# A change to a kernel

A Trainium2 kernel in raw Bass. Each change is traced through the code before it is run; then its result is given, and at the end why.

## The inputs

From the reference program:

~~~python
D_MODEL = 1024
BATCH = 1
SEQ = 512
DEPTH = 1
SSM_WIDTH = 512
SSM_GROUP = 16
SSM_GROUPS = SSM_WIDTH // SSM_GROUP
SSM_STATE = 64
DT_MIN = 1e-3
DT_MAX = 1e-1
N_HEADS = 8
HEAD_DIM = 64
ATTN_WIDTH = N_HEADS * HEAD_DIM
IDX_HEADS = 8
IDX_DIM = 64
TOPK_MAX = 256
Q_BLOCK = 128
N_EXPERTS = 64
TOP_K = 8
N_GROUPS = 8
TOPK_GROUPS = 4
EXPERT_DIM = 256
SHARED_DIM = 256
ROUTED_SCALE = 2.5
DISPATCH_BLOCK = 128
EPS = 1e-6
IN_SPLIT_SIZES = (SSM_WIDTH, ATTN_WIDTH, HEAD_DIM, HEAD_DIM, IDX_HEADS * IDX_DIM, IDX_DIM, IDX_HEADS, D_MODEL, D_MODEL)
IN_WIDTH = SSM_WIDTH + ATTN_WIDTH + 2 * HEAD_DIM + IDX_HEADS * IDX_DIM + IDX_DIM + IDX_HEADS + 2 * D_MODEL
kernel_name = "hybrid_s5_dsa_moe_adaln_block"
~~~

The reference program's inputs, by name, type and shape:

~~~text
x: float32 [1, 512, 1024]
c: float32 [1, 1024]
w_ada: float32 [1, 1024, 6144]
b_ada: float32 [1, 6144]
norm1_g: float32 [1, 1024]
w_in: float32 [1, 1024, 3784]
ssm_lambda_re: float32 [1, 32, 64]
ssm_lambda_im: float32 [1, 32, 64]
ssm_log_dt: float32 [1, 32]
ssm_b_re: float32 [1, 32, 64, 16]
ssm_b_im: float32 [1, 32, 64, 16]
ssm_c_re: float32 [1, 32, 16, 64]
ssm_c_im: float32 [1, 32, 16, 64]
ssm_d: float32 [1, 512]
ssm_w_glu: float32 [1, 512, 512]
ssm_b_glu: float32 [1, 512]
w_proj_ssm: float32 [1, 512, 1024]
w_proj_attn: float32 [1, 512, 1024]
w_out: float32 [1, 1024, 1024]
norm2_g: float32 [1, 1024]
w_router: float32 [1, 1024, 64]
router_bias: float32 [1, 64]
w_exp_gate: float32 [1, 64, 1024, 256]
w_exp_up: float32 [1, 64, 1024, 256]
w_exp_down: float32 [1, 64, 256, 1024]
w_sh_gate: float32 [1, 1024, 256]
w_sh_up: float32 [1, 1024, 256]
w_sh_down: float32 [1, 256, 1024]
norm_f_g: float32 [1024]
~~~

## The kernel

This version passes the check below. Parts that the changes do not touch are left out, as marked.

~~~python
import math
from contextlib import ExitStack
import concourse.bass as bass
from concourse import mybir
F32 = mybir.dt.float32
I32 = mybir.dt.int32
BF16 = mybir.dt.bfloat16
ALU = mybir.AluOpType
ACT = mybir.ActivationFunctionType
AX = mybir.AxisListType
P = 128
SEQ, DM = 512, 1024
TT, KD = SEQ // P, DM // P
# ... lines 14 to 24 left out
MASKED, TAKEN, LIM = -1.0e30, -3.0e38, -2.0e38
# ... lines 26 to 45 left out
def passes_in_order():
# ... lines 47 to 49 left out
    for kind in ORDER_OF_PASSES:
# ... lines 51 to 58 left out
        elif kind == "H":
# ... lines 60 to 77 left out
    column = {r: c for c, r in enumerate(ranks)}
# ... lines 79 to 84 left out
LOAD_OF = {j: n for n, j in enumerate(LOADS)}
FIRST_PASS, LAST_PASS = {}, {}
for _p, _units in enumerate(PASSES):
# ... lines 88 to 101 left out
BLOCK = {g: n for n, g in enumerate((i, s) for i in range(TT) for s in range(i + 1))}
def groups_in_order():
# ... lines 104 to 129 left out
    o += [(n, d) for d in range(4) for n in ("pa", "ps")]
    o += [("ga", d) for d in range(4, 8)]
    o += [(n, d) for d in range(4, 8) for n in ("pa", "ps")]
# ... lines 133 to 137 left out
BY_VECTOR = {"idx", "cT", "K", "mod", "ada", "v1", "v2", "lg", "xT", "lt", "ps", "pa", "out", "cn", "ids", "gP", "pos", "cnt"}
ORDER = {g: n for n, g in enumerate(groups_in_order())}
# ... lines 140 to 144 left out
def stream_items():
    o = [("A", n) for n in range(4)] + [("ssm", 0), ("misc", 0), ("qi", 0), ("gs", 0), ("q", 0), ("ga", 0), ("glu", 0), ("gs", 1)]
    o += [("pp", 0), ("pp", 1), ("ga", 1), ("out", 0), ("out", 1), ("sh", 0), ("shd", 0)]
    return o
ITEMS = {g: n for n, g in enumerate(stream_items())}
# ... lines 150 to 155 left out
LAST_USE.update({(_n, _h): (_n if _n != "pp" else "ps", 4 * _h + 3) for _n in ("gs", "ga", "pp") for _h in range(2)})
DMAS = {"misc": 3, "pp": 2, "sh": 2, ("A", 3): 2}
def a3(ap, n):
    return ap.rearrange("p (a b) -> p a b", a=n)
def build(nc, a, out):
    U2D = nc.dram_tensor("u2_rows", (SEQ, DM), F32, kind="Internal").ap()
    YD = nc.dram_tensor("expert_rows", (SEQ * EK, DM), F32, kind="Internal").ap()
    OVD = nc.dram_tensor("more_blocks", (MAXOV + 1, 4), I32, kind="Internal").ap()
    UD = nc.dram_tensor("u_ssm_rows", (SEQ, SW), F32, kind="Internal").ap()
    MODD = nc.dram_tensor("modulation_rows", (2, 2 * DM), F32, kind="Internal").ap()
    ctx = ExitStack()
    with ctx:
        def sb(name, shape, dt=F32):
            return ctx.enter_context(nc.sbuf_tensor(name, shape, dt))
# ... lines 170 to 172 left out
        H = sb("H", [P, TT, DM])
        ADA = sb("ADA", [P, 7 * DM])
        GATE2 = ADA[:, 6 * DM:7 * DM]
        uTs = sb("uTs", [P, KD * SEQ])
        uT = a3(uTs[:, :], KD)
        XT = sb("XT", [P, TT * DM])
# ... lines 179 to 181 left out
        UB = sb("UB", [P, 4096])
        ut4 = a3(UB[:, :], TT)
# ... lines 184 to 186 left out
        apart = [ADA[:, 0:2048], XT[:, 2048:4096]]
        scT64 = ADA[0:NE, 1024:1536]
        u2t4 = a3(XT[:, :], TT)
        kT = sb("kT", [P, SEQ])
        kiT = sb("kiT", [P, SEQ])
        vw = sb("vw", [P, TT, 72])
        GB = sb("GB", [P, DM])
        ident = sb("ident", [P, P])
        ones = sb("ones", [P, P])
        lower = sb("lower", [P, P])
        iota = sb("iota", [P, SEQ + HALF])
        sm = sb("sm", [P, 432])
        csil, c_in = sm[:, 0:8], sm[:, 8:16]
        ssq, rstd = sm[:, 16:20], sm[:, 20:24]
# ... lines 201 to 206 stand in the diff
        minus = sm[0:4, 428:432]
        tokp, tokt = sm[:, 192:196], sm[:, 276:280]
        pp1 = sm[:, 197:198]
        top8 = sm[:, 200:208]
        dsk = sm[0:GH, 208:240]
        rank_of = sm[0:NE, 300:300 + NE]
        junk1, junkp = sm[:, 240:241], sm[:, 242:243]
        kd = sm[0:GH, 300:428]
        score = sb("score", [P, 1152])
        sc_of = {1: score[:, 0:256], 2: score[:, 256:640], 3: score[:, 640:1152]}
        K16s = ADA[:, 5 * DM:6 * DM]
        K16 = K16s[64:64 + GH, :]
        uperm = K16s[0:NC, :]
        lamn = K16s[0:G, 0:256]
# ... lines 221 to 227 left out
        BAb, W2b = [BA, GATE2], [W2, ADA[:, 3 * DM:4 * DM]]
# ... lines 229 to 233 left out
        Hw = H[:].rearrange("p t d -> p (t d)")
# ... lines 235 to 244 left out
        max_rows = [GB[:, 512 * n:512 * (n + 1)] for n in range(2)]
        yaT = a3(work[:, 4352:6400], 4)
        sab = a3(work[:, 6400:8448], 4)
        tmpv = work[:, 8448:8960]
        sgb2 = a3(work[:, 8960:11008], 4)
        part_of_w = [Hw[:, 0:2048], Hw[:, 2048:4096], work[:, 0:2048], work[:, 2048:4096]]
        mod_sum = XT[:, 2048:4096]
        tmp2 = ADA[:, 0:512]
        wshd = [[GB[:, 0:512], kiT[:, :]], [GB[:, 512:1024], score[:, 0:512]]]
        sgb = a3(ADA[:, 0:2048], 4)
        ps = [ctx.enter_context(nc.psum_tensor(f"ps{b}", [P, 512], F32)) for b in range(8)]
        S = {}
        for n in """x_in c_in norm_in lam_in ct_in bt_in dt_in dsk_in bglu_in bias_in consts
                c_silu dt_exp angles sines squares u_tile ada_sum ada_row mod_sum x_again ada_out ada_in pool_turn u_perm inverse root empties ov_em b_ok ba_ok ca_ok w2_ok phase_args phases zeros place_ok shd_in shd_done shd_out sums_ok scan_zero g1_in rstd_ok modulation u_ok_v u_ok_s gates_ok toeplitz
                u_rows u_chunks rotated relu_done causal dist max_zero minus_ok mask_ok prob av_done y_att y2_ok mixed h_out
                u2_tile u2_rows masks chosen ranked weighed ids_ok slots
# ... lines 261 to 267 stand in the diff
        gathered = [ctx.enter_context(nc.semaphore(f"gathered{n}")) for n in range(2)]
        b_in = [ctx.enter_context(nc.semaphore(f"b_in{n}")) for n in range(3)]
        mod_in = [ctx.enter_context(nc.semaphore(f"modulation_in{n}")) for n in range(4)]
        rows_in = [ctx.enter_context(nc.semaphore(f"rows_in{n}")) for n in range(SLOTS + 1)]
        s_in = [ctx.enter_context(nc.semaphore(f"stream_in{s}")) for s in range(APART + 1)]
        gu_in = [ctx.enter_context(nc.semaphore(f"expert_gate_up_in{s}")) for s in range(SLOTS)]
        dn_in = [ctx.enter_context(nc.semaphore(f"expert_down_in{s}")) for s in range(SLOTS)]
        def bank(g):
            return ps[ORDER[g] % NB]
        def done(eng, g):
            eng.wait_ge(S["group_done"], ORDER[g] + 1)
            return bank(g)
        def taken(eng, g):
            v, n = TAKEN_OUT[g]
            eng.wait_ge(S["out_vector" if v else "out_scalar"], n)
# ... lines 283 to 292 left out
        def unused(eng, g):
            if g[0] == "A":
# ... lines 295 to 319 left out
        tok8 = sm[:, 284:288]
        ids = kT[0:1, 256:256 + NE].bitcast(I32)
        part_row = [sm[:, 280 + n:281 + n] for n in range(2)]
        part_place = [sm[:, 288 + n:289 + n] for n in range(2)]
# ... lines 324 to 342 left out
        idf = scr[:, 1312:1376]
        gT = ADA[0:NE, 1024:1536]
        ovrow = kT[0:1, 0:4 * (MAXOV + 2)].bitcast(I32)
        ovi = kT[:, 320:324].bitcast(I32)
        assert (MAXOV + 1) % 8 == 0 and 4 * (MAXOV + 2) <= 256
        OVG = (MAXOV + 1) // 4
        shared = [scr[:, 512:1024], scr[:, 0:512]]
        tmpd = scr[:, 1376:1888]
        SHD = [(t, n) for n in range(2) for t in range(TT)]
        def added(eng, p):
            if p >= 0:
                eng.wait_ge(y_added[p % 2], 16 * (p // 2 + 1))
        token_rows = YD.rearrange("(t p k) d -> t p (k d)", p=P, k=EK)
        PAIR = 2 * DM
# ... lines 357 to 363 stand in the diff
        home_in = [h for n, r in enumerate(slots_by_end)
                   for h in ((gu_in[r], 32 * n_loads[r]), (dn_in[r], 16 * n_loads[r]), (rows_in[n], 0))] + [(rows_in[SLOTS], 0)]
        row_in = {g: home_in[n] for n, g in enumerate(read_order)}
        def rows_arrived(eng, t, q):
            sem, before = row_in[t, q]
            eng.wait_ge(sem, before + 16)
        FURTHER = slots_by_end[SLOTS - 2:]
        block = ctx.enter_context(nc.Block())
        def reduce_angle(E, link, ang, n, t):
            link(E.tensor_scalar(n, ang, 1.0 / TWO_PI, MAGIC, ALU.mult, ALU.add))
            link(E.tensor_scalar(n, n, MAGIC, None, ALU.subtract))
            for c in (C1, C2, C3):
                link(E.tensor_scalar(t, n, c, None, ALU.mult))
                link(E.tensor_tensor(ang, ang, t, ALU.subtract))
# ... lines 378 to 384 left out
        def _(sp):
            def load(g):
# ... lines 387 to 397 left out
                if k == "A":
# ... lines 399 to 409 left out
                elif k == "pp":
                    for j, w in enumerate(("w_proj_ssm", "w_proj_attn")):
# ... lines 412 to 415 left out
                elif k == "sh":
                    for j, w in enumerate(("w_sh_gate", "w_sh_up")):
# ... lines 418 to 420 left out
            def rows_of_part(part):
# ... lines 422 to 425 left out
                for half in range(2):
                    c0 = DM * (2 * part + half)
                    to = GATE2 if c0 == 5 * DM else ADA[:, c0:c0 + DM]
                    sp.dma_start(to, MODD[part - 1:part, DM * half:DM * (half + 1)].broadcast_to((P, DM))).then_inc(S["ada_in"], 16)
            def state_tables():
                for dst, pair in ((B1, ("ssm_b_re", "ssm_b_im")), (B2, ("ssm_b_im", "ssm_b_re"))):
                    for half, w in enumerate(pair):
                        sp.dma_start(a3(dst, G)[64 * half:64 * half + 64], a[w][0].rearrange("g p h -> p g h")).then_inc(S["bt_in"], 16)
                for j in range(4):
                    for n, pair in enumerate((("ssm_c_re", "ssm_c_im"), ("ssm_c_im", "ssm_c_re"))):
                        for half, w in enumerate(pair):
# ... lines 437 to 442 left out
            sp.dma_start(H[:], a["x"][0].rearrange("(t p) d -> p t d", p=P)).then_inc(S["x_in"], 16)
# ... lines 444 to 448 left out
            for n in range(4):
                load(("A", n))
# ... lines 451 to 532 left out
            with sp.Fori(0, 4) as ja:
                with sp.If(n_ov > ja * OVG):
                    with sp.Fori(0, OVG // 2) as jb:
                        jj = ja * (OVG // 2) + jb
                        for u in range(2):
                            j = jj * 2 + u
                            with sp.If(n_ov > j + 2):
                                sp.wait_ge(S["ov_y"], j + 3)
                                sp.wait_ge(S["ov_x"], j * 16 + 48)
                                further(j + 2, u)
            sp.wait_ge(S["ov_sum"], n_ov + 1)
            for n, (t, q) in enumerate(read_order):
# ... lines 545 to 549 left out
                if n == 3 * SLOTS:
                    sp.wait_ge(S["all_added"], 1)
                    sp.wait_ge(S["ov_xs"], 1)
                    sp.wait_ge(S["ov_xv"], 1)
                sp.dma_start(y_part[t, q], token_rows[t][:, PAIR * q:PAIR * (q + 1)]).then_inc(row_in[t, q][0], 16)
            for t in range(TT - 1):
                sp.wait_ge(S["final"], t + 1)
                sp.dma_start(out[0, P * t:P * (t + 1), :], H[:, t, :]).then_inc(S["out_done"], 16)
            for n in range(2):
                sp.wait_ge(S["last_half"], n + 1)
                c = slice(512 * n, 512 * (n + 1))
                sp.dma_start(out[0, P * (TT - 1):P * TT, c], H[:, TT - 1, c]).then_inc(S["out_done"], 16)
            sp.wait_ge(S["out_done"], 16 * (TT + 1))
        @block.gpsimd
        def _(pool):
            n_o = [0]
            E = nc.gpsimd
            def link(ins):
                n_o[0] += 1
                ins.then_inc(S["pool_o"], 1)
                pool.wait_ge(S["pool_o"], n_o[0])
# ... lines 571 to 578 left out
            link(E.memset(ident[:], 0.0))
            E.affine_select(out=lower[:], in_=ones[:], compare_op=ALU.is_gt, fill=0.0, base=0,
                            pattern=[[1, P]], channel_multiplier=-1)
            E.affine_select(out=ident[:], in_=ident[:], compare_op=ALU.not_equal, fill=1.0, base=0,
# ... lines 583 to 643 left out
            def s5_tables(q):
# ... lines 645 to 656 left out
                for lo, n in ((0, 4), (4, 4), (8, 1)):
                    tt(v4(T512[:, 0:QG * n * GH]), coef(Z, n, q), powers(AimS, lo, n, q))
                    last = E.tensor_tensor(v4(CA)[:, :, lo:lo + n], v4(CA)[:, :, lo:lo + n],
                                           v4(T512[:, 0:QG * n * GH]), ALU.subtract)
                    if lo < 8:
                        link(last)
                last.then_inc(S["ca_ok"], 1)
                pool.wait_ge(S["ca_ok"], q + 1)
                tt(v4(W2), coef(Z, 8, q), powers(Are, 1, 8, q))
                for lo in (0, 4):
                    tt(v4(T512), coef(X, 4, q), powers(AimS, lo + 1, 4, q))
                    last = E.tensor_tensor(v4(W2)[:, :, lo:lo + 4], v4(W2)[:, :, lo:lo + 4], v4(T512), ALU.add)
                    if lo == 0:
                        link(last)
                last.then_inc(S["w2_ok"], 1)
# ... lines 672 to 680 left out
            E.memset(GB[:], 0.0).then_inc(S["max_zero"], 1)
            for i in range(TT):
                last = E.iota(Mb[i], [[1, P * (i + 1)]], base=-P * i, channel_multiplier=-1,
                              allow_small_or_imprecise_dtypes=True)
                if i == 0:
                    link(last)
                    last = E.affine_select(out=Mb[0], in_=Mb[0], compare_op=ALU.is_ge, fill=MASKED, base=0,
                                           pattern=[[-1, P]], channel_multiplier=1)
                last.then_inc(S["dist"], 1)
# ... lines 690 to 694 left out
            for n, home in enumerate(MOD_HOME):
# ... lines 696 to 704 left out
                if n == 11:
                    pool.wait_ge(S["mod_sum"], 10)
                    pool.dma_start(H[:], a["x"][0].rearrange("(t p) d -> p t d", p=P)).then_inc(S["x_again"], 16)
# ... lines 708 to 743 left out
            for _ in range(2):
                pool.sem_inc(S["ov_y"], 1)
                pool.sem_inc(S["ov_yo"], 1)
# ... lines 747 to 749 left out
            for p in range(NP):
# ... lines 751 to 754 left out
                if p == NP - 2:
# ... lines 756 to 758 left out
                    pool.sem_inc(S["ov_sum"], 1)
# ... lines 760 to 771 left out
            for _ in range(2):
                pool.sem_inc(S["ov_go"], 1)
            with pool.Fori(0, 4) as ja:
                with pool.If(n_ov > ja * OVG):
                    with pool.Fori(0, OVG // 2) as jb:
                        jj = ja * (OVG // 2) + jb
                        for u in range(2):
                            j = jj * 2 + u
                            with pool.If(n_ov > j):
                                pool.wait_ge(S["ov_idx"], j + 2)
                                gather(1 - u, OC + 1 - u, S["ov_x"])
                                pool.wait_ge(S["ov_yo"], j * 2 + 4)
                                scatter(ye[u], AC + u, S["ov_add"])
                                pool.wait_ge(S["ov_add"], j * 16 + 16)
                                pool.sem_inc(S["ov_go"], 1)
# ... lines 787 to 793 stand in the diff
            for t in range(TT - 1):
                pool.wait_ge(S["fin_scaled"], t + 1)
                E.tensor_tensor(H[:, t], H[:, t], GB[:], ALU.mult).then_inc(S["final"], 1)
        @block.scalar
        def _(act):
            A = nc.scalar.activation
            n_o = [0]
            def link(ins):
                n_o[0] += 1
                ins.then_inc(S["scalar_o"], 1)
                act.wait_ge(S["scalar_o"], n_o[0])
            for j, w in enumerate(("ssm_lambda_re", "ssm_lambda_im")):
                for half in range(2):
                    act.dma_start(lamn[:, P * j + 64 * half:P * j + 64 * half + 64], a[w][0]).then_inc(S["lam_in"], 16)
            act.dma_start(dtb, a["ssm_log_dt"][0:1, :].broadcast_to((P, G))).then_inc(S["dt_in"], 16)
# ... lines 809 to 811 left out
            A(csil, c_in, ACT.Silu).then_inc(S["c_silu"], 1)
            act.wait_ge(S["dt_in"], 16)
            A(dtb, dtb, ACT.Exp).then_inc(S["dt_exp"], 1)
            takes(A(lam, done(act, ("lam", 0))[:, 0:64], ACT.Copy), ("lam", 0))
            act.wait_ge(S["x_in"], 16)
            for t in range(TT):
                link(A(UB[:, DM:2 * DM], H[:, t, :], ACT.Square, accum_out=ssq[:, t:t + 1]))
            A(junk1, ssq[:, 3:4], ACT.Copy).then_inc(S["squares"], 1)
            def root(c, count):
                act.wait_ge(S["inverse"], count)
                A(rstd[:, c], rstd[:, c], ACT.Sqrt).then_inc(S["root"], 1)
            def out_copy(g, dst, width=512, func=ACT.Copy, view=None):
                b = done(act, g)
                src = b[:, 0:width] if view is None else view(b)
                takes(A(dst, src, func), g)
            root(slice(0, TT), 1)
            act.wait_ge(S["rstd_ok"], 1)
            for t in range(TT):
                A(ut4[:, t], H[:, t], ACT.Copy, scale=rstd[:, t:t + 1]).then_inc(S["u_tile"], 1)
# ... lines 831 to 834 left out
            A(E9, E9, ACT.Exp)
            A(AimS, AimS, ACT.Sin)
            A(Are, Are, ACT.Sin).then_inc(S["sines"], 1)
# ... lines 838 to 840 left out
            def phases(q):
                act.wait_ge(S["phase_args"], q + 1)
                A(SINb[q], SINb[q], ACT.Sin)
                A(COSb[q], COSb[q], ACT.Sin).then_inc(S["phases"], 1)
            def arrange_u(q):
# ... lines 846 to 849 left out
                A(uperm.rearrange("c (g s h) -> c s g h", g=QG, s=CH), src.rearrange("c s (g h) -> c s g h", g=QG),
                  ACT.Copy).then_inc(S["u_perm"], 1)
# ... lines 852 to 855 left out
            def s5_apply(q):
# ... lines 857 to 870 left out
                for g in range(QG):
                    o = NC * (g % 2)
                    ins = A(Yv[:, QG * q + g], b[o:o + NC, P * (g // 2):P * (g // 2 + 1)].rearrange("c (t h) -> c t h", h=GH), ACT.Copy)
                takes(ins, ("y", q))
            def indexer(i):
                w = P * (i + 1)
                for h in range(NH):
# ... lines 878 to 880 left out
                    A(b[:, 0:w], b[:, 0:w], ACT.Relu).then_inc(S["relu_done"], 1)
            act.wait_ge(S["modulation"], 1)
            taken(act, ("uT", TT - 1, 1))
            for k in range(1, KD, 2):
                A(uT[:, k], uT[:, k], ACT.Identity, scale=scT[:, k:k + 1], bias=shT[:, k:k + 1]).then_inc(S["u_ok_s"], 1)
# ... lines 886 to 890 left out
            for half in range(2):
                A(kiT[64 * half:64 * half + 64], b[0:64, :], ACT.Copy)
                ins = A(kT[64 * half:64 * half + 64], b[64:128, :], ACT.Copy)
            takes(ins, ("kkT", 0))
            b = done(act, ("vwT", 0))
            takes(A(vwT, b[0:72, :], ACT.Copy), ("vwT", 0))
# ... lines 897 to 913 left out
            for m in range(4):
                b = done(act, ("qT", m))
                for par in range(2):
                    o, h = 64 * par, 2 * m + par
                    ins = A(qT[o:o + 64, m, :], b[o:o + 64, :], ACT.Copy, scale=2.0 ** (h + 1) * HD ** -0.5)
# ... lines 919 to 921 left out
            A(sgb, sgb, ACT.Sigmoid)
            for step in steps_of_attention():
# ... lines 924 to 929 left out
                elif kind == "L":
                    n = BLOCK[i, step[2]]
                    for par in range(2):
                        taken(act, ("lt", i, step[2], par))
                        e = eb[(2 * n + par) % 6]
                        for m in range(4):
                            ins = A(e[:, P * m:P * (m + 1)], e[:, P * m:P * (m + 1)], ACT.Exp, scale=2.0 ** -(2 * m + par + 1))
# ... lines 937 to 940 left out
            A(sab, sab, ACT.Sigmoid)
            A(sgb2, sgb2, ACT.Sigmoid).then_inc(S["gates_ok"], 1)
            for m in range(4):
                b = done(act, ("glu", m))
                takes(A(eb[m], b[:], ACT.Sigmoid, bias=bglu[:, m:m + 1]), ("glu", m))
# ... lines 946 to 948 left out
            act.dma_start(GB[:], a["norm2_g"][0:1, :].broadcast_to((P, DM))).then_inc(S["norm_in"], 16)
# ... lines 950 to 952 left out
            for t in range(TT):
# ... lines 954 to 957 left out
                A(ADA[:, DM:2 * DM], H[:, t, :], ACT.Square, accum_out=ssq[:, t:t + 1]).then_inc(S["squares"], 1)
                root(slice(t, t + 1), 2 + t)
            turned(TT - 1)
            b = done(act, ("rt", 0))
            takes(A(scT64, b[0:NE, :], ACT.Sigmoid), ("rt", 0))
# ... lines 963 to 968 left out
            def copy_x(par, tr, count, s):
                act.wait_ge(tr, count)
                A(xgT[par][:, 0:4], a3(ps[1][:, :], 4), ACT.Copy).then_inc(s, 1)
            def silu(gu, count, s):
                act.wait_ge(gu, count)
                A(hg, ps[0][:, 0:ED], ACT.Silu).then_inc(s, 1)
            taken(act, ("sh", 3))
            copy_x(0, S["x_tr"], 1, S["x_out_s"])
            for p in range(NP):
                if p == len(SHD) + 1:
                    act.wait_ge(S["shd_out"], len(SHD))
                    act.dma_start(GB[:], a["norm_f_g"].rearrange("(a d) -> a d", a=1).broadcast_to((P, DM))).then_inc(S["norm_in"], 16)
                silu(S["gu_done"], p + 1, S["g_silu"])
                if p + 1 < NP:
                    copy_x((p + 1) % 2, S["x_tr"], p + 2, S["x_out_s"])
                else:
                    copy_x(0, S["ov_xt"], 1, S["ov_xs"])
            act.wait_ge(S["ov_row"], 16)
            n_ov = act.value_load(ovrow[0:1, 0:1], min_val=0, max_val=MAXOV)
            with act.Fori(0, 4) as ja:
                with act.If(n_ov > ja * OVG):
                    with act.Fori(0, OVG // 2) as jb:
                        jj = ja * (OVG // 2) + jb
                        for u in range(2):
                            j = jj * 2 + u
                            with act.If(n_ov > j):
# ... lines 995 to 1007 stand in the diff
            n_o = [0]
            def link(ins):
                n_o[0] += 1
                ins.then_inc(S["vector_o"], 1)
                dve.wait_ge(S["vector_o"], n_o[0])
            def signal(ins, s, count):
                ins.then_inc(S[s], 1)
                dve.wait_ge(S[s], count)
            def out(ins, g):
                takes(ins, g)
                taken(dve, g)
            def ada_row(part):
                dve.wait_ge(b_in[part], 64)
                dve.wait_ge(S["ada_sum"], 4 + part)
                V.tensor_tensor(ada_rows[part], ada_rows[part], ps[5][:, :], ALU.add).then_inc(S["ada_row"], 1)
            def rms_scale(c, count):
                link(V.tensor_scalar(var[:, c], ssq[:, c], 1.0 / DM, EPS, ALU.mult, ALU.add))
                V.reciprocal(rstd[:, c], var[:, c]).then_inc(S["inverse"], 1)
                dve.wait_ge(S["root"], count)
                link(V.tensor_tensor(newt[:, c], rstd[:, c], rstd[:, c], ALU.mult))
                link(V.tensor_tensor(newt[:, c], newt[:, c], var[:, c], ALU.mult))
                link(V.tensor_scalar(newt[:, c], newt[:, c], -0.5, 1.5, ALU.mult, ALU.add))
                link(V.tensor_tensor(rstd[:, c], rstd[:, c], newt[:, c], ALU.mult))
            dve.wait_ge(S["squares"], 1)
            rms_scale(slice(0, TT), 1)
            V.tensor_copy(junk1, rstd[:, 0:1]).then_inc(S["rstd_ok"], 1)
# ... lines 1034 to 1039 left out
            V.tensor_copy(junk1, scT[:, 0:1]).then_inc(S["modulation"], 1)
# ... lines 1041 to 1043 left out
            def s5_kernel(q):
# ... lines 1045 to 1047 left out
                link(V.tensor_tensor(a3(kd, QG), bc(ident[0:GH, 0:GH], QG, 1), bc(dsk[:, QG * q:QG * (q + 1)], GH, 2), ALU.mult))
# ... lines 1049 to 1089 left out
            def top_k(i, r0, r1):
                if r0 == 0:
                    dve.wait_ge(S["causal"], i)
                for _ in range(r0, r1):
                    link(V.max(top8, sc_of[i]))
                    link(V.match_replace(sc_of[i], top8, sc_of[i], TAKEN))
# ... lines 1096 to 1114 left out
            top_k(1, 0, 16)
            top_k(2, 0, 16)
# ... lines 1117 to 1140 left out
                if n >= 3:
                    dve.wait_ge(S["av_done"], n - 2)
                for par in range(2):
                    g = ("lt", i, s, par)
                    ins = V.tensor_tensor(a3(eb[(2 * n + par) % 6], 4), a3(done(dve, g)[:, :], 4), bc(MTb[i][:, P * s:P * (s + 1)], 4, 1), ALU.add)
                    takes(ins, g)
            def attended(i):
                dve.wait_ge(S["av_done"], BLOCK[i, i] + 1)
                link(V.reciprocal(tmpv, ps[7][:, :]))
                V.tensor_tensor(yaT[:, :, P * i:P * (i + 1)], a3(ps[6][:, :], 4), a3(tmpv, 4), ALU.mult).then_inc(S["y_att"], 1)
            V.tensor_scalar(minus, ident[0:4, 0:4], -1.0, None, ALU.mult).then_inc(S["minus_ok"], 1)
            dve.wait_ge(S["minus_ok"], 1)
            dve.wait_ge(S["max_zero"], 1)
            mask(0)
# ... lines 1155 to 1170 stand in the diff
            top_k(3, 9, 12)
            masked(2, 0)
            masked(2, 1)
            top_k(3, 12, 16)
            mask(3)
            masked(2, 2)
            largest(3, 0, 2)
            attended(2)
            largest(3, 2, 4)
            spread(3)
            for s in range(4):
                masked(3, s)
            attended(3)
            for m in range(4):
# ... lines 1185 to 1199 left out
            summed = 0
            dve.wait_ge(S["gates_ok"], 1)
            for d in range(KD):
# ... lines 1203 to 1205 left out
                b = done(dve, ("ps", d))
                out(V.tensor_tensor(tmpv, b[:], (sgb, sgb2)[d // 4][:, d % 4], ALU.mult), ("ps", d))
                signal(V.tensor_tensor(mixT[:, d], mixT[:, d], tmpv, ALU.add), "mixed", d + 1)
                modulation_terms(summed, summed + MOD_STEPS.get(d, 0))
                summed += MOD_STEPS.get(d, 0)
# ... lines 1211 to 1214 left out
            for t in range(TT):
                for n in range(2):
                    b = done(dve, ("out", t, n))
                    hh = H[:, t, 512 * n:512 * (n + 1)]
                    out(V.tensor_tensor(tmp2, b[:], ADA[:, 2 * DM + 512 * n:2 * DM + 512 * (n + 1)], ALU.mult), ("out", t, n))
                    signal(V.tensor_tensor(hh, hh, tmp2, ALU.add), "h_out", 2 * t + n + 1)
                if t == 0:
                    dve.wait_ge(S["ada_in"], 16 * 4)
                    link(V.scalar_tensor_tensor(ADA[:, 4 * DM:5 * DM], ADA[:, 4 * DM:5 * DM], 1.0, GB[:], ALU.add, ALU.mult))
                dve.wait_ge(S["squares"], 2 + t)
                rms_scale(slice(t, t + 1), 2 + t)
                link(V.scalar_tensor_tensor(u2t4[:, t], H[:, t], rstd[:, t:t + 1], ADA[:, 4 * DM:5 * DM], ALU.mult, ALU.mult))
                signal(V.tensor_tensor(u2t4[:, t], u2t4[:, t], ADA[:, 3 * DM:4 * DM], ALU.add), "u2_tile", t + 1)
# ... lines 1228 to 1307 left out
            def take_list(col, to, s, count, L=ps[5]):
# ... lines 1309 to 1317 left out
            def copy_x(par, tr, count, s):
                dve.wait_ge(tr, count)
                V.tensor_copy(xgT[par][:, 4:8], a3(ps[2][:, :], 4)).then_inc(s, 1)
            def hidden(si, count, s):
                dve.wait_ge(si, count)
                V.tensor_tensor(hs, hg, ps[0][:, ED:2 * ED], ALU.mult).then_inc(s, 1)
            def hidden_t(ht, count, s):
                dve.wait_ge(ht, count)
                V.tensor_copy(hTe, a3(ps[3][:, 0:2 * P], 2)).then_inc(s, 1)
# ... lines 1327 to 1329 left out
            for p in range(2):
                dve.wait_ge(S["list_done"], p + 1)
                take_list(p, p, em_s, p + 1, ps[6])
# ... lines 1333 to 1349 left out
            def shared_out(n_th):
                t, n = SHD[n_th]
                hh = H[:, t, 512 * n:512 * (n + 1)]
                dve.wait_ge(S["shd_done"], n_th + 1)
                signal(V.tensor_tensor(tmpd, ps[4][:, :], GATE2[:, 512 * n:512 * (n + 1)], ALU.mult), "shd_out", n_th + 1)
# ... lines 1355 to 1360 left out
            def gated(par, col):
                for n in range(2):
                    c = slice(512 * n, 512 * (n + 1))
                    ins = V.scalar_tensor_tensor(ye[par][:, c], ps[6 + n][:, :], gat[:, col:col + 1], GATE2[:, c], ALU.mult, ALU.mult)
# ... lines 1365 to 1400 left out
            with dve.Fori(0, 4) as ja:
                with dve.If(n_ov > ja * OVG):
                    with dve.Fori(0, OVG // 2) as jb:
                        jj = ja * (OVG // 2) + jb
                        for u in range(2):
                            j = jj * 2 + u
                            with dve.If(n_ov > j):
                                more_hot(j + 1, 1 - u)
                                dve.wait_ge(S["ov_ldone"], j + 2)
                                dve.wait_ge(S["ov_yo"], j * 2 + 2)
                                take_list(OC + 1 - u, None, (S["ov_em"], S["ov_idx"]), j + 2)
                                hidden(S["ov_silu"], j + 1, S["ov_h"])
                                copy_x(1 - u, S["ov_xt"], j + 2, S["ov_xv"])
                                hidden_t(S["ov_ht"], j + 1, S["ov_hts"])
                                dve.wait_ge(S["ov_y"], j + 3)
                                dve.wait_ge(S["ov_go"], j + 1)
                                added(dve, NP - 2)
                                added(dve, NP - 1)
# ... lines 1419 to 1452 stand in the diff
            mm = nc.tensor.matmul
            def tr(o, i):
                k = i.shape[0]
                return nc.tensor.transpose(o, i, ident[0:k, 0:k])
            def begin(g):
                n = ORDER[g]
                assert n == begun[0], (g, n, begun[0])
                begun[0] += 1
                if n >= NB:
                    taken(pe, AT[n - NB])
                return bank(g)
            def end(ins):
                ins.then_inc(S["group_done"], 1)
            begun = [0]
# ... lines 1467 to 1471 left out
            def product(g, chunks, rows_=P, cols=512):
                b = begin(g)
                for k, (l, r) in enumerate(chunks):
                    ins = mm(b[0:rows_, 0:cols], l, r, start=(k == 0), stop=(k == len(chunks) - 1))
# ... lines 1476 to 1481 left out
            def ada_piece(n):
                j = n
                slot = arrived(pe, ("A", n))
# ... lines 1485 to 1487 left out
                for k in range(2):
                    col = csil[:, 2 * j + k:2 * j + k + 1].broadcast_to((P, 32))
                    for q in range(4):
                        ins = mm(ps[5][32 * q:32 * (q + 1), :], col, w[k][:, 512 * q:512 * (q + 1)],
                                 start=(j == 0 and k == 0), stop=(j == 3 and k == 1))
                ins.then_inc(S["ada_sum"], 1)
            def modulation_part(part):
                pe.wait_ge(S["ada_row"], part)
                pe.wait_ge(S["mod_sum"], KD * part)
                for q in range(4):
                    ins = mm(ps[5][32 * q:32 * (q + 1), :], ones[:, 0:32], mod_sum[:, 512 * q:512 * (q + 1)], start=True, stop=True)
# ... lines 1499 to 1508 left out
            def s5_build(q):
# ... lines 1510 to 1516 left out
                for n in range(2):
                    b = begin(("K", q, n))
                    for g in range(4):
                        gg = 4 * n + g
                        CA = CAb[q % 2]
                        ins = mm(b[0:GH, P * g:P * (g + 1)], Xb[:, GH * (QG * q + gg):GH * (QG * q + gg + 1)],
# ... lines 1523 to 1530 left out
            def s5_apply(q):
# ... lines 1532 to 1534 left out
                for g in range(QG):
                    ins = mm(b[:, NC * g:NC * (g + 1)], W1[:, P * g:P * (g + 1)], uc[:, NC * g:NC * (g + 1)], start=True, stop=True)
                end(ins)
                b = begin(("v2", q))
                for g in range(QG):
                    for half in range(2):
                        o = 64 * half
                        ins = mm(b[o:o + 64, NC * g:NC * (g + 1)], W1[:, P * g + 64 - o:P * g + P - o], uc[:, NC * g:NC * (g + 1)],
# ... lines 1543 to 1552 left out
                for j in range(QG // 2):
                    both = [(gg, slice(NC * gg, NC * (gg + 1)), b[NC * (gg % 2):NC * (gg % 2 + 1), P * j:P * (j + 1)])
                            for gg in (2 * j, 2 * j + 1)]
                    for gg, c, o in both:
                        mm(o, GC[:, c], CA[:, 144 * gg + GH:144 * (gg + 1)], start=True, stop=False)
                    for gg, c, o in both:
                        mm(o, GS[:, c], W2[:, P * gg:P * (gg + 1)], start=False, stop=False)
                    for gg, c, o in both:
                        ins = mm(o, uc[:, c], W3[:, P * gg:P * (gg + 1)], start=False, stop=True)
# ... lines 1562 to 1571 left out
            for t in range(TT):
                pe.wait_ge(S["u_tile"], t + 1)
                transposed_rows("uT", t, ut4)
# ... lines 1575 to 1582 left out
            for t in range(TT):
                b = begin(("ssm", t))
                for k in range(KD):
                    if t == 0:
                        pe.wait_ge(S["u_ok_s" if k % 2 else "u_ok_v"], k // 2 + 1)
                    ins = mm(b[:, :], uT[:, k, P * t:P * (t + 1)], w[:, k], start=(k == 0), stop=(k == KD - 1))
# ... lines 1589 to 1596 left out
            end(product(("vwT", 0), [(w[:, k, P:P + 72], uT[:, k]) for k in range(KD)], rows_=72))
# ... lines 1598 to 1631 left out
            def by_query(i, j0, j1):
                w, nb = P * (i + 1), heads_per_bank(i)
                for j in range(j0, j1):
                    b = [begin(("lg", i, j, par)) for par in range(2)]
                    for k in range(nb):
                        ins = [mm(b[par][:, w * k:w * (k + 1)], qT[64 * par:64 * par + 64, j * nb + k, P * i:P * (i + 1)],
# ... lines 1638 to 1655 left out
            def by_key(i, s):
                b = [begin(("lt", i, s, par)) for par in range(2)]
                for par in range(2):
                    o = 64 * par
                    mm(a3(b[par][:, :], 4), kT[o:o + 64, P * s:P * (s + 1)], qT[o:o + 64, :, P * i:P * (i + 1)], start=True, stop=False)
                taken(pe, ("xT", i))
                for par in range(2):
                    o = 64 * par
                    end(mm(b[par][:, :], ones[o:o + 64, :], max_rows[i % 2][o:o + 64, :], start=False, stop=True))
            def values(i, s):
# ... lines 1666 to 1669 left out
                for to, left in ((6, vw[:, s, 0:HD]), (7, ones[:, 0:HD])):
                    for par in range(2):
                        ins = mm(ps[to][64 * par:64 * par + 64, :], left, eb[(2 * n + par) % 6], start=(s == 0), stop=(s == i))
# ... lines 1673 to 1692 left out
            def branches(half):
                wp = arrived(pe, ("pp", half))
                for d in range(4 * half, 4 * half + 4):
                    for name, y, o in (("pa", yaT, 2048), ("ps", y2T, 0)):
                        if name == "ps" and d == 0:
# ... lines 1698 to 1706 left out
            def rows_out(b, t, n, k0, k1):
                for k in range(k0, k1):
                    ins = mm(b[:, :], mixT[:, k, P * t:P * (t + 1)], w[n][:, k], start=(k == 0), stop=(k == KD - 1))
# ... lines 1710 to 1727 left out
            def scores(b, c0, c1):
                for k in range(KD):
                    ins = mm(b[0:NE, c0:c1], wr[:, k], uT[:, k, c0:c1], start=(k == 0), stop=(k == KD - 1))
# ... lines 1731 to 1737 left out
            def shared_part(b, m, k0, k1):
                for k in range(k0, k1):
                    ins = mm(b[:, :], w[:, k, P * m:P * (m + 1)], uT[:, k], start=(k == 0), stop=(k == KD - 1))
# ... lines 1741 to 1751 left out
            for t in range(TT):
                mm(b[:, 0:NE], ones[:], Mm[:, t], start=(t == 0), stop=(t == TT - 1))
            for t in range(TT):
                ins = mm(b[0:NE, NE:NE + 1], Mm[:, t], ones[:, 0:1], start=(t == 0), stop=(t == TT - 1))
# ... lines 1756 to 1767 left out
            for t in range(TT):
                ins = mm(b[:, NE * t:NE * (t + 1)], gT[:, P * t:P * (t + 1)], perm, start=True, stop=True)
# ... lines 1770 to 1773 left out
            for t in range(TT):
                for q in range(t + 1):
                    ins = mm(b[:, NE * t:NE * (t + 1)], (ones if q < t else lower)[:], Mm[:, q], start=(q == 0), stop=(q == t))
# ... lines 1777 to 1779 left out
            def make_list(hot_p, rhs, s, L=ps[5]):
                for t in range(TT):
                    ins = mm(L[:, 0:RC], hot_p[:, t], rhs(t), start=(t == 0), stop=(t == TT - 1))
                ins.then_inc(s, 1)
            def turn_x(par, s):
                for k in range(KD):
                    ins = tr(ps[1 + k // 4][:, P * (k % 4):P * (k % 4 + 1)], xg[par].rearrange("s (p k) -> s k p", k=KD)[:, k])
                ins.then_inc(s, 1)
            def gate_up(par, r, s):
                for k in range(KD):
                    ins = mm(a3(ps[0][:, :], 2), xgT[par][:, k], wgu[r][:, k], start=(k == 0), stop=(k == KD - 1))
                ins.then_inc(s, 1)
            def tiles(units):
                t = []
                for j, _, r0, n in units:
                    w = QUARTER if len(units) == 2 and units[0][3] == SLIM else n
                    for lo in range(r0, r0 + n, w):
                        t.append((slice(lo, lo + w), j, LOAD_OF[j] % SLOTS))
                return t
            def list_pass(p, L=ps[5]):
# ... lines 1800 to 1803 left out
                for t in range(TT):
                    for c, j, _ in tiles(units):
                        ins = mm(L[c, 0:RC], hot_p[:, t, c], RG[:, t, j, :], start=(t == 0), stop=(t == TT - 1))
                ins.then_inc(S["list_done"], 1)
            def gate_up_pass(p):
# ... lines 1809 to 1816 left out
                for k in range(KD):
                    for c, _, r in tiles(units):
                        ins = mm(a3(ps[0][c, :], 2), xgT[par][:, k, c], wgu[r][:, k], start=(k == 0), stop=(k == KD - 1))
                ins.then_inc(S["gu_done"], 1)
            def turn_h(s):
                for k in range(2):
                    ins = tr(ps[3][:, P * k:P * (k + 1)], hs.rearrange("s (p k) -> s k p", k=2)[:, k])
                ins.then_inc(s, 1)
            def down(r, s):
                for n in range(2):
                    for k in range(2):
                        ins = mm(ps[6 + n][:, :], hTe[:, k], a3(wdn[r], 2)[:, k, 512 * n:512 * (n + 1)], start=(k == 0), stop=(k == 1))
                ins.then_inc(s, 1)
            def down_pass(p):
# ... lines 1831 to 1841 left out
                for n in range(2):
                    for k in range(2):
                        for c, _, r in tiles(units):
                            ins = mm(ps[6 + n][c, :], hTe[:, k, c], a3(wdn[r], 2)[:, k, 512 * n:512 * (n + 1)], start=(k == 0), stop=(k == 1))
# ... lines 1846 to 1851 left out
            for p in range(2):
# ... lines 1853 to 1856 left out
                list_pass(p, ps[6])
# ... lines 1858 to 1860 left out
            def shared_down(n_th):
# ... lines 1862 to 1866 left out
                for k in range(2):
                    ins = mm(ps[4][:, :], shared[k][:, P * t:P * (t + 1)], wshd[k][n], start=(k == 0), stop=(k == 1))
# ... lines 1869 to 1902 left out
            with pe.Fori(0, 4) as ja:
                with pe.If(n_ov > ja * OVG):
                    with pe.Fori(0, OVG // 2) as jb:
                        jj = ja * (OVG // 2) + jb
                        for u in range(2):
                            j = jj * 2 + u
                            with pe.If(n_ov > j):
                                more_list(j + 1, 1 - u)
                                pe.wait_ge(S["ov_xs"], j + 1)
                                pe.wait_ge(S["ov_xv"], j + 1)
                                pe.wait_ge(ov_w[u], jj * 48 + 48)
                                gate_up(u, FURTHER[u], S["ov_gu"])
                                pe.wait_ge(S["ov_x"], j * 16 + 32)
                                turn_x(1 - u, S["ov_xt"])
                                pe.wait_ge(S["ov_h"], j + 1)
                                turn_h(S["ov_ht"])
                                pe.wait_ge(S["ov_hts"], j + 1)
                                pe.wait_ge(S["ov_xs"], j + 2)
                                pe.wait_ge(S["ov_xv"], j + 2)
                                pe.wait_ge(S["ov_yo"], j * 2 + 2)
                                down(FURTHER[u], S["ov_y"])
# ... lines 1924 to 1948 stand in the diff
          "w_sh_down", "norm_f_g"]
def kernel(**inputs):
    import numpy as np
    import concourse.bacc as bacc
    from concourse.bass_utils import run_bass_kernel_spmd
    nc = bacc.Bacc("TRN2", target_bir_lowering=False, num_devices=1)
    arrays, aps = {}, {}
    for name in INPUTS:
        v = np.ascontiguousarray(inputs[name])
        arrays[f"in_{name}"] = v
        aps[name] = nc.dram_tensor(f"in_{name}", v.shape, mybir.dt.from_np(v.dtype), kind="ExternalInput").ap()
    out = nc.dram_tensor("out_dram", (1, SEQ, DM), F32, kind="ExternalOutput").ap()
    build(nc, aps, out)
    r = run_bass_kernel_spmd(nc, [arrays], core_ids=[0])
    return r.results[0]["out_dram"]
~~~

## The check

Each version is built for the chip and then run in the instruction-level simulator with its race detector on. The run must end, and the outputs must be finite and agree with the reference within bounds. A version can fail by a data race, a semaphore race, a deadlock, NaN or inf, wrong values, a read of memory that it has not written, or a refusal by the build. The simulator fills memory that was never written with NaN and refuses most reads of bytes that still belong to an earlier tile.

## Change 1, to the kernel above

~~~diff
--- before.py
+++ after.py
@@ -201,6 +201,7 @@
         sg, nsg = sm[:, 24:25], sm[:, 25:26]
         bglu = sm[:, 28:32]
         shT, scT, g1T = sm[:, 252:260], sm[:, 260:268], sm[:, 268:276]
+        sq_half = [ssq, sm[:, 292:296]]
         var, newt = sm[:, 244:248], sm[:, 248:252]
         wis = sm[:, 32:64].rearrange("p (t h) -> p t h", t=TT)
         mx = sm[:, 64:96]
@@ -261,7 +262,7 @@
                 group_done out_scalar out_vector vector_o scalar_o pool_o
                 x_zero slot_hot list_done list_out x_tr x_out_s x_out_v gu_done g_silu h_ok hT_done hT_out expert_done
                 y_out_v ov_list ov_out ov_row ov_go ov_hot ov_ldone ov_idx ov_x ov_xt ov_xs ov_xv ov_gu
-                ov_silu ov_h ov_ht ov_hts ov_y ov_yo ov_add ov_sum all_added folded fin_rms fin_scaled fin_add fin_sq last_half final out_done""".split():
+                ov_silu ov_h ov_ht ov_hts ov_y ov_yo ov_add ov_sum all_added folded folded_v rows_added fin_rms fin_scaled fin_sq last_half final out_done""".split():
             S[n] = ctx.enter_context(nc.semaphore(n))
         y_added = [ctx.enter_context(nc.semaphore(f"y_added{n}")) for n in range(2)]
         ov_w = [ctx.enter_context(nc.semaphore(f"ov_weights{n}")) for n in range(2)]
@@ -357,7 +358,8 @@
         last_load = {n % SLOTS: n for n in range(NE)}
         slots_by_end = sorted(range(SLOTS), key=lambda r: LAST_PASS[last_load[r]])
         read_order = [(t, q) for q in range(4) for t in range(TT)]
-        FOLDED = [(2, 1), (3, 1), (2, 2), (3, 2)]
+        FOLDED = [(0, 1), (1, 1), (2, 1), (3, 1), (2, 2), (3, 2)]
+        FOLDED_V = [(0, 2), (1, 2)] + [(t, 3) for t in range(TT)]
         part_homes = [slots[r][:, PAIR * n:PAIR * (n + 1)] for r in slots_by_end for n in range(3)] + [XT[:, 0:PAIR]]
         y_part = {g: part_homes[n] for n, g in enumerate(read_order)}
         n_loads = [sum(n % SLOTS == r for n in range(NE)) for r in range(SLOTS)]
@@ -787,7 +789,7 @@
                                 pool.sem_inc(S["ov_sum"], 1)
             pool.wait_ge(S["ov_x"], n_ov * 16 + 16)
             pool.sem_inc(S["all_added"], 1)
-            for n, (t, q) in enumerate(FOLDED):
+            for t, q in FOLDED:
                 rows_arrived(pool, t, q)
                 y = y_part[t, q]
                 E.tensor_tensor(y[:, 0:DM], y[:, 0:DM], y[:, DM:2 * DM], ALU.add).then_inc(S["folded"], 1)
@@ -995,13 +997,19 @@
                                 silu(S["ov_gu"], j + 1, S["ov_silu"])
                                 copy_x(1 - u, S["ov_xt"], j + 2, S["ov_xs"])
             A(junk1, tokp[:, 0:1], ACT.Sqrt)
+            def scaled(t):
+                act.wait_ge(S["fin_rms"], t + 1)
+                for n in range(2):
+                    ins = A(H[:, t, 512 * n:512 * (n + 1)], ps[2 * t + n][:, :], ACT.Copy, scale=rstd[:, t:t + 1])
+                ins.then_inc(S["fin_scaled"], 1)
             for t in range(TT):
-                act.wait_ge(S["fin_add"], t + 1)
-                A(ut4[:, t], H[:, t, :], ACT.Square, accum_out=ssq[:, t:t + 1]).then_inc(S["fin_sq"], 1)
+                for n in range(2):
+                    act.wait_ge(S["sums_ok"], 2 * t + n + 1)
+                    link(A(ut4[:, t, 512 * n:512 * (n + 1)], ps[2 * t + n][:, :], ACT.Square, accum_out=sq_half[n][:, t:t + 1]))
+                A(junk1, ssq[:, t:t + 1], ACT.Copy).then_inc(S["fin_sq"], 1)
                 root(slice(t, t + 1), 6 + t)
-                if t < TT - 1:
-                    act.wait_ge(S["fin_rms"], t + 1)
-                    A(H[:, t, :], H[:, t, :], ACT.Copy, scale=rstd[:, t:t + 1]).then_inc(S["fin_scaled"], 1)
+                if t:
+                    scaled(t - 1)
         @block.vector
         def _(dve):
             V = nc.vector
@@ -1155,16 +1163,16 @@
             mask(1)
             largest(0, 0, 1)
             largest(1, 0, 2)
-            top_k(3, 0, 6)
+            top_k(3, 0, 4)
             spread(0)
             spread(1)
             mask(2)
             masked(0, 0)
             masked(1, 0)
             masked(1, 1)
+            top_k(3, 4, 9)
             largest(2, 0, 2)
             attended(0)
-            top_k(3, 6, 9)
             largest(2, 2, 4)
             attended(1)
             spread(2)
@@ -1419,34 +1427,32 @@
                                 row_of_sum(AC + u, OC + u)
                                 gated(u, OC + u).then_inc(S["ov_yo"], 2)
             dve.wait_ge(S["norm_in"], 32)
-            def add_rows(t, q, ks):
+            for t in range(TT):
+                rows_arrived(dve, t, 0)
+                link(V.tensor_tensor(H[:, t], H[:, t], y_part[t, 0][:, 0:DM], ALU.add))
+                V.tensor_tensor(H[:, t], H[:, t], y_part[t, 0][:, DM:2 * DM], ALU.add).then_inc(S["rows_added"], 1)
+            def fold(t, q):
                 rows_arrived(dve, t, q)
-                for k in ks:
-                    link(V.tensor_tensor(H[:, t], H[:, t], y_part[t, q][:, DM * k:DM * (k + 1)], ALU.add))
+                y = y_part[t, q]
+                V.tensor_tensor(y[:, 0:DM], y[:, 0:DM], y[:, DM:2 * DM], ALU.add).then_inc(S["folded_v"], 1)
             def scaled(t):
                 c = slice(t, t + 1)
                 dve.wait_ge(S["fin_sq"], t + 1)
+                link(V.tensor_tensor(ssq[:, c], ssq[:, c], sq_half[1][:, c], ALU.add))
                 rms_scale(c, 6 + t)
                 if t < TT - 1:
-                    V.tensor_copy(junk1, rstd[:, c]).then_inc(S["fin_rms"], 1)
+                    V.tensor_copy(sm[:, 241:242], rstd[:, c]).then_inc(S["fin_rms"], 1)
                     return
-                for d in (slice(0, DM // 2), slice(DM // 2, DM)):
-                    V.scalar_tensor_tensor(H[:, t, d], H[:, t, d], rstd[:, c], GB[:, d], ALU.mult, ALU.mult).then_inc(S["last_half"], 1)
-            def sums_added(t):
                 for n in range(2):
-                    c = slice(512 * n, 512 * (n + 1))
-                    dve.wait_ge(S["sums_ok"], 2 * t + n + 1)
-                    ins = V.tensor_tensor(H[:, t, c], H[:, t, c], ps[2 * t + n][:, :], ALU.add)
-                ins.then_inc(S["fin_add"], 1)
-            for t in range(TT):
-                add_rows(t, 0, (0, 1))
-            for t in range(2):
-                add_rows(t, 2, (1,))
-            for t in range(TT):
-                add_rows(t, 3, (1,))
-                sums_added(t)
-                if t:
-                    scaled(t - 1)
+                    d = slice(512 * n, 512 * (n + 1))
+                    V.scalar_tensor_tensor(H[:, t, d], ps[2 * t + n][:, :], rstd[:, c], GB[:, d], ALU.mult, ALU.mult).then_inc(S["last_half"], 1)
+            for t, q in FOLDED_V[:4]:
+                fold(t, q)
+            scaled(0)
+            fold(*FOLDED_V[4])
+            scaled(1)
+            fold(*FOLDED_V[5])
+            scaled(2)
             scaled(TT - 1)
         @block.tensor
         def _(pe):
@@ -1924,25 +1930,26 @@
             pe.wait_ge(S["ov_xs"], 1)
             pe.wait_ge(S["ov_xv"], 1)
             pe.wait_ge(S["y_out_v"], NP)
-            summed = set()
-            def rows_summed(t, q, ks):
+            started = set()
+            def summed(t, rows_, last=False):
+                for n in range(2):
+                    ins = mm(ps[2 * t + n][:, :], ident[:], rows_[:, 512 * n:512 * (n + 1)], start=t not in started, stop=last)
+                    if last:
+                        ins.then_inc(S["sums_ok"], 1)
+                started.add(t)
+            def folded(t, q):
                 if (t, q) in FOLDED:
                     pe.wait_ge(S["folded"], FOLDED.index((t, q)) + 1)
                 else:
-                    rows_arrived(pe, t, q)
-                for n in range(2):
-                    for k in ks:
-                        ins = mm(ps[2 * t + n][:, :], ident[:], y_part[t, q][:, DM * k + 512 * n:DM * k + 512 * (n + 1)],
-                                 start=(t not in summed and k == ks[0]), stop=(q == 3))
-                    if q == 3:
-                        ins.then_inc(S["sums_ok"], 1)
-                summed.add(t)
-            for t in range(2):
-                rows_summed(t, 1, (0, 1))
-            for t, q in FOLDED[:2] + [(0, 2), (1, 2)] + FOLDED[2:]:
-                rows_summed(t, q, (0,))
+                    pe.wait_ge(S["folded_v"], FOLDED_V.index((t, q)) + 1)
+                summed(t, y_part[t, q][:, 0:DM], q == 3)
             for t in range(TT):
-                rows_summed(t, 3, (0,))
+                pe.wait_ge(S["rows_added"], t + 1)
+                summed(t, H[:, t])
+                folded(t, 1)
+            for q in (2, 3):
+                for t in range(TT):
+                    folded(t, q)
 INPUTS = ["x", "c", "w_ada", "b_ada", "norm1_g", "w_in", "ssm_lambda_re", "ssm_lambda_im", "ssm_log_dt", "ssm_b_re",
           "ssm_b_im", "ssm_c_re", "ssm_c_im", "ssm_d", "ssm_w_glu", "ssm_b_glu", "w_proj_ssm", "w_proj_attn", "w_out",
           "norm2_g", "w_router", "router_bias", "w_exp_gate", "w_exp_up", "w_exp_down", "w_sh_gate", "w_sh_up",
~~~

### Trace

1. The hunks in order.
 - `sq_half = [ssq, sm[:, 292:296]]`: a second column set for sums of squares.
 - Semaphores: `fin_add` goes; `folded_v` and `rows_added` come.
 - `FOLDED` (GpSimd) grows from 4 to 6 pieces; `FOLDED_V` (VectorE) is new with 6.
 - GpSimd: only the loop header changes.
 - ScalarE: squares come from PSUM halves `ps[2t+n]` into `ut4`; `scaled(t)` writes `H[:, t]` from PSUM.
 - VectorE attention: `top_k(3, ...)` is split 0-4, 4-9 and its second part moves up.
 - VectorE tail: adds q=0 rows into H, folds pieces, no longer adds PSUM to H; the marker copy goes to `sm[:, 241:242]`.
 - TensorE: H itself and the folded pieces are summed into `ps[2t+n]`.

2. Are all 16 pieces counted once? q=0: four, both 1024-wide halves added to H by VectorE. q=1: `FOLDED` indices 0..3. q=2: t=0,1 at `FOLDED_V` 0,1 and t=2,3 at `FOLDED` 4,5. q=3: `FOLDED_V` 2..5. Each fold adds the upper half into `y[:, 0:DM]`, and `summed` multiplies exactly that by `ident`. So H + q0 + q1 + q2 + q3 is complete, with nothing doubled.

3. PSUM flags. For t=0, `summed(0, H[:, 0])` has `start=t not in started`, true for n=0 and n=1 because `started.add(t)` stands after the n loop. These are banks 0 and 1; t=3 uses banks 6 and 7. Later pieces have start false, and `stop` is set at q=3. One group per bank is open at a time, so clearing one bank's bits touches no other, as the Trainium skill's PSUM page states. Each output is 512 fp32, exactly one bank.

4. Waits of TensorE. For t=0..3: `rows_added` >= t+1, then `folded` >= t+1. For q=2: `folded_v` 1, 2, then `folded` 5, 6. For q=3: `folded_v` 3, 4, 5, 6. VectorE's folds run (0,2), (1,2), (0,3), (1,3), then (2,3), (3,3): values 1..6 match. `sums_ok` rises on the last matmul of each bank in the order 2t+n+1, which is what ScalarE waits for. Matmuls complete in program order by the TensorE page, so that increment also covers earlier reads of H and y.

5. Can the interleaving deadlock? VectorE after four folds enters `scaled(0)`, waiting `fin_sq` 1. ScalarE needs `sums_ok` 1 and 2; TensorE needs `folded` 6 and `folded_v` 3. GpSimd's six folds precede its wait on `fin_scaled`, so they depend only on arrivals. VectorE raises `inverse` 6, ScalarE's `root(..., 6)` answers, and `fin_rms` becomes 1.
 Trip t=1: `folded_v` 4 already stands, so `sums_ok` 4 and `fin_sq` 2 come. ScalarE waits `inverse` 7; VectorE does fold (2,3), then `scaled(1)`, raising 7. ScalarE then runs `scaled(0)`.
 Trip t=2: `folded_v` 5 is met; VectorE folds (3,3) and enters `scaled(2)`; `inverse` 8.
 Trip t=3: `folded_v` 6 was raised before `scaled(2)`; `fin_sq` 4, `inverse` 9, then ScalarE's `scaled(2)` with `fin_rms` 3. `fin_scaled` ends at 3, as GpSimd's `range(TT - 1)` needs. The chain runs out.

6. Does ScalarE overwrite H[:, t] while TensorE reads it? `scaled(t)` follows waits on both `sums_ok` values of t, and every read of H[:, t] precedes those matmuls. VectorE's last write of H[:, t] raised `rows_added` before TensorE read it. `fin_scaled` hangs on the second half only; ScalarE's queue is strict FIFO per the PSUM page, and the two halves are disjoint. The unlinked run ending in `S["sines"]` relies on that same order. For t=3 VectorE writes H after `fin_sq` 4, reached through `sums_ok` 8.

7. Sums of squares. Each Square is linked, then `A(junk1, ssq[:, t:t + 1], ACT.Copy)` raises `fin_sq`, so both accumulators have landed. VectorE adds `sq_half[1][:, c]` into `ssq[:, c]` with a link before `rms_scale`. Its overwrite of `ssq` comes after the Copy has read it. Only 512 columns go into each accumulator, and the sum is divided by 1024 in `rms_scale`: right.

8. Does `link` on ScalarE survive the runtime loop? Its count is static, so a link inside the `If` would break it. The printed loop body has only `silu` and `copy_x`, which increment other semaphores. The count holds for any `n_ov`.

9. Are columns 292:296 and 241 free? Printed neighbours are `part_place` at 288:290, `rank_of` and `kd` from 300, `junk1` at 240 and `junkp` at 242. No printed name covers them; some lines are left out. Each column of both is written before it is read.
 With `junk1` now written only by ScalarE in the tail, the old VectorE write there no longer shares it.

10. Bank users before the new sums. TensorE first waits `rows_added` 1, which lies after all overflow work in VectorE's program and needs an arrival issued by SP only after `ov_sum` reaches `n_ov + 1`. The `ov_xs` and `ov_xv` of the last block were awaited inside the loop before `down`. During the tail, ScalarE reads banks 2t and 2t+1 only after their last matmul, and VectorE reads 6 and 7 after ScalarE's squares of them, while ScalarE's `scaled(2)` reads 4 and 5. No bank has two engines.

11. Operands. VectorE's last `scalar_tensor_tensor` takes one PSUM tensor, an SBUF scalar and `GB`: one PSUM input is allowed. GpSimd sees SBUF only. Matmul operands are SBUF fp32, as before. `norm_in` 32 is awaited by VectorE before `fin_rms`, and GpSimd's read of `GB` follows through `fin_scaled`.
 Scratch `ut4`: at t=0 every q=0..2 piece is already consumed, since TensorE orders q=3 last, as under the old order; no earlier write than before relative to the pieces.

12. Moved `top_k`. Rounds are 0-4, 4-9, 9-12, 12-16: sixteen in all, before `mask(3)`. The `causal` wait stays in the first call. It uses no PSUM group, so the bank order is unchanged; `top8` was already rewritten before `mask(2)` in the old order. Does `largest` lean on `top8`? Its body is left out; the maxima have their own `mx`.

13. Semaphore count grows by one.

14. Weighing. No fault was found. The riskiest new access is ScalarE's write of H[:, t] against TensorE's reads, closed by `act.wait_ge(S["sums_ok"], 2 * t + n + 1)`. The remaining doubt is the unseen use of `sm` columns. The version is expected to pass.

Verdict before the run: it passes the check (chance of passing: 86 in 100).

### Result

The version passed the check.

## Why change 1 passed

A near version failed with a data race:

~~~text
RaceCondition: Single-core race (core 0)
WRITE(sm) without proper synchronization with prior op WRITE(sm) which is DVE instruction #1055, but this WRITE is only synchronized with DVE instructions through #1050.
Prior Instruction I-6258 : DVE TensorCopy wait:S[vector_o]>=294 out=[dt.float32@sm_set+240:[[432, 128], [1, 1]]] in=[dt.float32@sm_set+20:[[432, 128], [1, 1]]]  update:S[fin_rms]++1
Current Instruction I-3942 : ACT Activation wait:S[scalar_o]>=8 out=[dt.float32@sm_set+240:[[432, 128], [1, 1]]] in=[dt.float32@sm_set+17:[[432, 128], [1, 1]], 0, 1, 0] func=ActivationFunctionType.Copy  update:S[fin_sq]++1
  Fil
~~~

From that version to this one:

~~~diff
--- before.py
+++ after.py
@@ -1442,5 +1442,5 @@
                 rms_scale(c, 6 + t)
                 if t < TT - 1:
-                    V.tensor_copy(junk1, rstd[:, c]).then_inc(S["fin_rms"], 1)
+                    V.tensor_copy(sm[:, 241:242], rstd[:, c]).then_inc(S["fin_rms"], 1)
                     return
                 for n in range(2):
~~~

The easiest place to break was the `fin_rms` marker copy. On ScalarE, trip t now writes `junk1` with `A(junk1, ssq[:, t:t + 1], ACT.Copy)`, and `scaled(t - 1)`, which holds the `fin_rms` wait, runs only later in that trip. Before the trip 1 Copy, ScalarE has therefore met only `inverse` 6, from the reciprocal, and not `fin_rms` 1.

The near version sent VectorE's marker to `junk1` too. The message names that pair: I-6258 reads sm column 20 (`rstd[:, 0:1]`) and updates `fin_rms`. I-3942 reads column 17 (`ssq[:, 1:2]`) and updates `fin_sq`. Both write column 240. ScalarE is synchronized only through DVE #1050 while the copy is #1055. Four linked operations and the copy follow the reciprocal in `rms_scale` and `scaled`, which fits #1050 being the reciprocal.

`V.tensor_copy(sm[:, 241:242], rstd[:, c])` moves the marker to a column that no printed ScalarE line touches. In the kernel before the change, ScalarE wrote no `junk1` inside the tail loop, and its one `ACT.Sqrt` write came before the `fin_sq` that VectorE awaited.

The deciding rule, from the message, is that two engines' writes to one address need an ordering wait even if nobody uses the value. The simulator pass settles nothing about a chip.

The trace in hindsight. One clause of step 11 is false: "no earlier write than before relative to the pieces". The first half of `ut4[:, t]` is now written after `sums_ok` 2t+1 alone, while the old Square waited for `fin_add`, which follows both sums, so the second matmul on piece (t, 3) may still be reading; the simulator found no conflict there. Step 9 touched the decisive point, "`junk1` now written only by ScalarE in the tail", but did not show why sharing would race: ScalarE's trip 1 Copy precedes its `fin_rms` wait. Step 14 named H as the riskiest access instead.

Step 8 is supported: four links at the start plus two in each of trips 0 and 1 give the printed `scalar_o` of 8. Step 6 leaned on strict FIFO, which the PSUM page states for queues, not for completion; the simulator accepted it. Steps 9, 11 and 12 rested partly on left-out lines (`sm` columns, slot homes, `largest`); the pass settles those for the simulator.

To carry over. When a change moves a wait later in a loop or adds a marker write on another engine, check the dummy destination like any buffer: list each engine's writes to it and the semaphore value that each has met beforehand.
